# Adaptive-norm block with window and stick-breaking attention, gated projection and final norm

A Trainium2 kernel in Tile, and a series of changes to it. Each change is traced through the code, then its result is given.

The kernel handles the sequence in sections of 512 rows: it normalises and modulates `x`, splits it into two fp16 halves, and projects it with three matmul passes per contraction tile. `main` builds one list, `fill`, from chunk and V items, counted in units, and from input and output items, and attention groups are interleaved with it. TensorE accumulates in PSUM, ScalarE and VectorE evacuate and split, GpSimd takes part of the elementwise work, and the sync queue issues most loads and all transposing DMAs. Most tiles come from `Ring` objects that cycle through tags of one slot each, so a tile waits for the last access of the tile `n` allocations earlier. The region `self.wo` first stages fp32 columns of `w_ada`, and `setup_wo_items` later turns it into the gated fp16 halves of `w_out` that `o_items` reads.

## The inputs

The reference program's inputs, by name, type and shape:

~~~text
x: float32 [1, 4096, 1024]
c: float32 [1, 1024]
w_ada: float32 [1, 1024, 3072]
b_ada: float32 [1, 3072]
norm_g: float32 [1, 1024]
w_in: float32 [1, 1024, 3328]
sinks: float32 [1, 8]
w_out: float32 [1, 1024, 1024]
final_g: float32 [1024]
~~~

## The kernel

This version passes the check below. Parts that the changes do not touch are left out, as marked.

~~~python
from contextlib import ExitStack
import concourse.bass as bass
import concourse.tile as tile
from concourse import mybir
from concourse._compat import with_exitstack
F32 = mybir.dt.float32
F16 = mybir.dt.float16
BF16 = mybir.dt.bfloat16
I32 = mybir.dt.int32
U8 = mybir.dt.uint8
AF = mybir.ActivationFunctionType
ALU = mybir.AluOpType
PSUM = bass.MemoryType.PSUM
DRAM = bass.MemoryType.DRAM
D = 1024
KD = D // 128
NCH = 26
VCH = (8, 9, 10, 11, 21)
SBQ, SBK, SBV, SBG, SWQ, SWK, SWV, SWG = 0, 4, 8, 12, 16, 20, 21, 22
T = 512
NB = T // 128
EPS = 1e-6
HS = 16.0
WS = 1024.0
PROJ = 1.0 / (HS * WS)
YS = 1.0 / 16.0
OUTS = 1.0 / (YS * WS)
NEG = -1e30
OORD = (4, 5, 6, 7, 0, 1, 2, 3)
TICK = 5200.0
LAG, LAG2, TAIL = 8000.0, 3000.0, 2500.0
PASSES = ((0, 0), (0, 1), (1, 0))
REACH = 64
class Ring:
    def __init__(self, pool, n):
        self.pool, self.n, self.at = pool, n, {}
    def tile(self, shape, dtype, tag=None, name=None):
        if tag is None:
            return self.pool.tile(shape, dtype, name=name)
        i = self.at.get(tag, 0)
        self.at[tag] = i + 1
        return self.pool.tile(shape, dtype, tag=f"{tag}{i % self.n}", name=name)
class Kern:
    def __init__(self, tc, x, c, w_ada, b_ada, norm_g, w_in, sinks, w_out, final_g, out):
        self.tc, self.nc = tc, tc.nc
        self.x, self.c, self.w_ada, self.b_ada, self.norm_g = x[0], c, w_ada[0], b_ada, norm_g
        self.w_in, self.sinks, self.w_out, self.final_g, self.out = w_in[0], sinks, w_out[0], final_g, out[0]
        self.S = self.x.shape[0]
        self.NS = self.S // T
        self.general = False
    def open_const(self, ctx):
        tc, nc = self.tc, self.nc
        p = ctx.enter_context(tc.tile_pool(name="const", bufs=1))
        self.const = p
        d = ctx.enter_context(tc.tile_pool(name="dram", bufs=1, space=DRAM))
        self.wsc = {i: d.tile([128, KD, 2, 128], F16, name=f"wsc{i}") for i in range(NCH) if i not in VCH}
        self.ident = p.tile([128, 128], F32, name="ident")
        self.wo = p.tile([128, KD, 2, D], F16, name="wo")
        self.wv = p.tile([128, KD, 2, 640], F16, name="wv")
        self.bias = p.tile([128, 256], BF16, name="bias")
        self.d1 = p.tile([128, 4, 128 + REACH], U8, name="d1")
        self.ones = p.tile([128, 1], F32, name="ones")
        self.arow = d.tile([1, D], F32, name="arow")
        self.srow = d.tile([1, D], F32, name="srow")
        self.a16 = p.tile([128, KD], F32, name="a16")
        self.s16 = p.tile([128, KD], F32, name="s16")
        self.sink = p.tile([128, 8], F32, name="sink")
        self.nsink = p.tile([128, 8], F32, name="nsink")
        self.mh = p.tile([128, 1], F32, name="mh")
        self.alive = p.tile([128, 4], F32, name="alive")
    def open_work(self, ctx, sfx, bufs):
        self.P = {}
        for nm, n in bufs.items():
            kw = dict(space=PSUM) if nm in ("mm", "z", "pv") else {}
            self.P[nm] = Ring(ctx.enter_context(self.tc.tile_pool(name=nm + sfx, bufs=1, **kw)), n)
    def f32t(self):
        return self.P["f"].tile([128, D], F32, tag="f", name="f")
    def mm(self):
        return self.P["mm"].tile([128, 512], F32, tag="mm", name="mm")
    def setup_small(self):
        nc = self.nc
        P = self.P
        rows = P["f"].tile([40, 128], F32, tag="f", name="rows")
# ... lines 84 to 94 left out
        col = self.const.tile([128, 40], F32, name="col")
        nc.vector.tensor_copy(col, ps[:, 0:40])
        cond = self.const.tile([128, KD], F32, name="cond")
# ... lines 98 to 100 left out
    def mod_part(self, which, k, st):
        nc = self.nc
        acc = self.acc0
        ck = self.cond[:, k:k + 1]
        if k == 0:
            nc.vector.tensor_scalar(out=acc, in0=st, scalar1=ck, scalar2=None, op0=ALU.mult)
        else:
            nc.vector.scalar_tensor_tensor(out=acc, in0=st, scalar=ck, in1=acc, op0=ALU.mult, op1=ALU.add)
    def mod_load(self, which, k, st):
        self.nc.sync.dma_start(out=st, in_=self.w_ada[k * 128:(k + 1) * 128, which * D:(which + 1) * D])
    def bc(self, name):
        return self.P["bc"].tile([128, D], F32, tag="bc", name=name)
    def mod_cols(self, which):
        nc = self.nc
        ps = self.P["pv"].tile([128, 512], F32, tag="pv", name="modps")
        for j in range(KD):
            nc.tensor.matmul(out=ps[:, j:j + 1], lhsT=self.acc0[:, j * 128:(j + 1) * 128], rhs=self.ones[:, 0:1],
                             start=True, stop=True)
        mod = self.const.tile([128, KD], F32, name=f"mod{which}")
        o = 16 + which * KD
        nc.vector.tensor_tensor(out=mod, in0=ps[:, 0:KD], in1=self.col[:, o:o + KD], op=ALU.add)
        return mod
    def setup_x0(self):
        nc = self.nc
        stage = self.wo.rearrange("p m e n -> p m (e n)").bitcast(F32)
        xs = [self.x_load(self.x[b * 128:(b + 1) * 128, :]) for b in range(2)]
        for k in range(KD):
            self.mod_load(1, k, stage[:, k])
        xs += [self.x_load(self.x[b * 128:(b + 1) * 128, :]) for b in range(2, NB)]
        xT = self.P["hT"].tile([128, KD, T], F32, tag="hT", name="xT")
        hT = self.new_hT(0)
        for b in range(2):
            self.x_norm(xs[b], hT[:, b, 0])
        self.run_later(9)
        for k in range(KD):
            self.mod_part(1, k, stage[:, k])
            self.mod_load(0, k, stage[:, k])
        for b in range(2, NB):
            self.x_norm(xs[b], hT[:, b, 0])
        self.run_later(9)
        scale = self.mod_cols(1)
        nc.vector.tensor_scalar(out=self.a16, in0=scale, scalar1=1.0, scalar2=HS, op0=ALU.add, op1=ALU.mult)
        nc.vector.tensor_tensor(out=self.a16, in0=self.a16, in1=self.col[:, 8:16], op=ALU.mult)
        for k in range(KD):
            ps = self.mm()
            for b in range(NB):
                nc.tensor.transpose(ps[:, b * 128:(b + 1) * 128], xs[b][:, k * 128:(k + 1) * 128], self.ident)
            nc.scalar.activation(xT[:, k, :], ps, AF.Identity, scale=self.a16[:, k:k + 1])
        self.stage_load()
        self.stage_load()
        self.stage_load()
        for k in range(KD):
            self.mod_part(0, k, stage[:, k])
        shift = self.mod_cols(0)
        self.stage_split()
        nc.vector.tensor_scalar(out=self.s16, in0=shift, scalar1=HS, scalar2=None, op0=ALU.mult)
        for k in range(KD):
            xk = xT[:, k, :].rearrange("p (b t) -> p b t", t=128)
            nc.scalar.activation(hT[:, :, 0, k, :], xk, AF.Identity, bias=self.s16[:, k:k + 1])
            nc.vector.scalar_tensor_tensor(out=hT[:, :, 1, k, :], in0=xk, scalar=self.s16[:, k:k + 1],
                                           in1=hT[:, :, 0, k, :], op0=ALU.add, op1=ALU.subtract)
        for row, col in ((self.arow, self.a16), (self.srow, self.s16)):
            nc.sync.dma_start(out=row.rearrange("o (k p) -> p (o k)", p=128), in_=col)
    def new_hT(self, s):
        self.hT[s] = self.P["hT"].tile([128, NB, 2, KD, 128], F16, tag="hT", name="hT")
        return self.hT[s]
    def setup_masks(self):
        nc = self.nc
        nc.sync.dma_start(out=self.sink, in_=self.sinks.to_broadcast([128, 8]))
        nc.vector.tensor_scalar(out=self.nsink, in0=self.sink, scalar1=-1.0, scalar2=None, op0=ALU.mult)
        rel = self.P["nb"].tile([128, 256], F32, tag="nb", name="rel")
        nc.gpsimd.iota(rel, pattern=[[-1, 256]], base=128, channel_multiplier=1,
                       allow_small_or_imprecise_dtypes=True)
        nc.vector.tensor_scalar(out=self.bias, in0=rel, scalar1=-1.0, scalar2=None, op0=ALU.mult)
        nc.gpsimd.affine_select(out=self.bias, in_=self.bias, pattern=[[-1, 256]], compare_op=ALU.is_ge,
                                fill=NEG, base=128, channel_multiplier=1)
        nc.gpsimd.affine_select(out=self.bias, in_=self.bias, pattern=[[1, 256]], compare_op=ALU.is_ge,
                                fill=NEG, base=-1, channel_multiplier=-1)
        self.stick_ends(self.d1, REACH)
    def stick_ends(self, out, reach):
        nc = self.nc
        d1 = self.P["beta"].tile([128, 4, 128 + reach], F32, tag="beta", name="d1f")
        nc.gpsimd.memset(d1, 1.0)
        nc.gpsimd.affine_select(out=d1, in_=d1, pattern=[[0, 4], [1, 128 + reach]], compare_op=ALU.is_ge,
                                fill=0.0, base=-reach, channel_multiplier=-1)
        nc.vector.tensor_copy(out, d1)
    def setup_wo_items(self):
        nc = self.nc
        pool = self.P["yT"].pool
        half = lambda i, name: pool.tile([128, 512], F32, tag=f"yT{i}", name=name)
        gb = [half(8 + n, "gb") for n in range(2)]
        raw = self.wo.rearrange("p m e n -> p m (e n)").bitcast(F32)
        st = {}
        def gates(k):
            ck = self.cond[:, k:k + 1]
            for n in range(2):
                t = raw[:, k, n * 512:(n + 1) * 512]
                if k == 0:
                    nc.vector.tensor_scalar(out=gb[n], in0=t, scalar1=ck, scalar2=None, op0=ALU.mult)
                else:
                    nc.vector.scalar_tensor_tensor(out=gb[n], in0=t, scalar=ck, in1=gb[n], op0=ALU.mult, op1=ALU.add)
            self.later(4, lambda: nc.sync.dma_start(out=raw[:, k], in_=self.w_out[k * 128:(k + 1) * 128, :]))
        def bcast():
            for k in range(KD):
                sl = gb[k // 4][:, (k % 4) * 128:(k % 4 + 1) * 128]
                nc.vector.scalar_tensor_tensor(out=sl, in0=self.ident, scalar=self.col[:, 32 + k:33 + k], in1=sl,
                                               op0=ALU.mult, op1=ALU.add)
            ones = st["ones"] = half(10, "onesq")[:, 0:128]
            nc.vector.memset(ones, 1.0)
        def spread():
            pss = [self.mm(), self.mm()]
            for n in range(2):
                nc.tensor.matmul(out=pss[n], lhsT=st["ones"], rhs=gb[n], start=True, stop=True)
            for n in range(2):
                nc.vector.tensor_scalar(out=gb[n], in0=pss[n], scalar1=WS, scalar2=None, op0=ALU.mult)
        def wo(m):
            t = [half(10 + n, "wot") for n in range(2)]
            for n in range(2):
                nc.vector.tensor_tensor(out=t[n], in0=raw[:, m, n * 512:(n + 1) * 512], in1=gb[n], op=ALU.mult)
            self.later(2, lambda: halves(t, m))
        def halves(t, m):
            for n in range(2):
                sl = slice(n * 512, (n + 1) * 512)
                nc.scalar.activation(self.wo[:, m, 0, sl], t[n], AF.Copy)
                nc.gpsimd.tensor_tensor(out=self.wo[:, m, 1, sl], in0=t[n], in1=self.wo[:, m, 0, sl], op=ALU.subtract)
        return [lambda k=k: self.mod_load(2, k, raw[:, k]) for k in range(KD)] + \
            [lambda k=k: gates(k) for k in range(KD)] + [bcast, spread] + [lambda m=m: wo(m) for m in range(KD)]
    def stage_load(self):
        if self.spos[0] < len(self.sorder):
            c = self.sorder[self.spos[0]]
            self.spos[0] += 1
            st = self.f32t().rearrange("p (k n) -> p k n", n=128)
            self.nc.sync.dma_start(out=st, in_=self.w_in[:, c * 128:(c + 1) * 128].rearrange("(k p) n -> p k n", p=128))
            self.staged.append(st)
    def stage_split(self):
        nc = self.nc
        if self.spos[1] >= self.spos[0]:
            return
        c = self.sorder[self.spos[1]]
        self.spos[1] += 1
        st = self.staged.pop(0)
        if SBV <= c < SBV + 4:
            dst = self.wv[:, :, :, (c - SBV) * 128:(c - SBV + 1) * 128]
        elif c == SWV:
            dst = self.wv[:, :, :, 512:640]
        else:
            dst = self.wq[(0, c)] = self.P["w"].tile([128, KD, 2, 128], F16, tag="w", name="w")
        nc.scalar.activation(dst[:, :, 0, :], st, AF.Copy, scale=WS)
        nc.vector.scalar_tensor_tensor(out=dst[:, :, 1, :], in0=st, scalar=WS, in1=dst[:, :, 0, :],
                                       op0=ALU.mult, op1=ALU.subtract)
        if c not in VCH:
            self.later(4, lambda: nc.sync.dma_start(out=self.wsc[c][:], in_=dst))
    def w_prefetch(self, s, c):
        t = self.wq[(s, c)] = self.P["w"].tile([128, KD, 2, 128], F16, tag="w", name="w")
        self.nc.scalar.dma_start(out=t, in_=self.wsc[c][:])
    def load_fg(self):
        self.fg = self.bc("fg")
        self.nc.sync.dma_start(out=self.fg, in_=self.final_g.unsqueeze(0).to_broadcast([128, D]))
    def load_mod(self):
        self.ab, self.sb = self.bc("ab"), self.bc("sb")
        self.nc.sync.dma_start(out=self.ab, in_=self.arow.to_broadcast([128, D]))
        self.nc.sync.dma_start(out=self.sb, in_=self.srow.to_broadcast([128, D]))
    def rinv(self, ssq):
        nc = self.nc
        r = self.P["sm"].tile([128, 1], F32, tag="r", name="r")
        nc.gpsimd.tensor_scalar(out=r, in0=ssq, scalar1=1.0 / D, scalar2=EPS, op0=ALU.mult, op1=ALU.add)
        nc.gpsimd.tensor_tensor(out=r, in0=r, in1=self.mh, op=ALU.pow)
        return r
    def x_load(self, src):
        xt = self.f32t()
        self.nc.sync.dma_start(out=xt, in_=src)
        return xt
    def ssq(self, xt, junk):
        junk = junk.rearrange("p k t -> p (k t)").bitcast(BF16)
        ssq = self.P["sm"].tile([128, 1], F32, tag="ssq", name="ssq")
        self.nc.scalar.activation(junk, xt, AF.Square, accum_out=ssq)
        return self.rinv(ssq)
    def x_norm(self, xt, junk):
        r = self.ssq(xt, junk)
        self.later(2, lambda: self.nc.vector.tensor_scalar(out=xt, in0=xt, scalar1=r, scalar2=None, op0=ALU.mult))
    def later(self, n, fn):
        if self.general:
            fn()
        else:
            self.deferred.append([n, fn])
    def run_later(self, n=1):
        todo = self.deferred
        self.deferred = []
        for d in todo:
            d[0] -= n
            if d[0] <= 0:
                d[1]()
            else:
                self.deferred.append(d)
    def x_items(self, s, row0):
        nc = self.nc
        st = {}
        def load(b):
            if b == 0:
                self.load_mod()
            st[b] = self.x_load(self.x[bass.ds(row0 + b * 128, 128), :])
        def norm(b):
            xt = st[b]
            r = self.ssq(xt, self.hT[s][:, b, 0])
            self.later(2, lambda: modulate(xt, r))
        def modulate(xt, r):
            nc.vector.scalar_tensor_tensor(out=xt, in0=xt, scalar=r, in1=self.ab, op0=ALU.mult, op1=ALU.mult)
            nc.gpsimd.tensor_tensor(out=xt, in0=xt, in1=self.sb, op=ALU.add)
        def split(b):
            xt = st[b]
            hi = self.P["hi"].tile([128, D], F16, tag="hi", name="hi")
            lo = xt.bitcast(F16)[:, 0:D]
            nc.scalar.activation(hi, xt, AF.Copy)
            nc.gpsimd.tensor_tensor(out=lo, in0=xt, in1=hi, op=ALU.subtract)
            st[b] = (hi, lo)
        def turn(b):
            hl = st.pop(b)
            for e in range(2):
                nc.sync.dma_start_transpose(out=self.hT[s][:, b, e], in_=hl[e])
        return [[(0.0, lambda f=f, b=b: f(b)) for f in (load, norm, split, turn)] for b in range(NB)]
    def chunk_items(self, s, c, evac):
        nc = self.nc
        st = {}
        items = []
        def part(k0):
            if k0 == 0:
                st["ps"] = self.mm()
                self.advance_w(s)
            elif k0 == 4 and s == 0 and self.spos[1] < 13:
                self.advance_w(s)
            w, hT, ps = self.wq[(s, c)], self.hT[s], st["ps"]
            for k in range(k0, k0 + 2):
                for i, (a, b) in enumerate(PASSES):
                    nc.tensor.matmul(out=ps, lhsT=w[:, k, a, :], rhs=hT[:, :, b, k, :],
                                     start=(k == 0 and i == 0), stop=(k == KD - 1 and i == 2))
            if k0 == KD - 2:
                evac(ps)
                del self.wq[(s, c)]
        for k0 in range(0, KD, 2):
            items.append((1300.0, lambda k0=k0: part(k0)))
        return items
    def split_heads(self, ps, dst, scale=(PROJ, PROJ)):
        nc = self.nc
        a, b = scale
        nc.scalar.activation(dst[0:64, 0], ps[0:64], AF.Copy, scale=a)
        nc.scalar.activation(dst[64:128, 1], ps[64:128], AF.Copy, scale=b)
        nc.vector.scalar_tensor_tensor(out=dst[64:128, 0], in0=ps[0:64], scalar=a, in1=dst[0:64, 0],
                                       op0=ALU.mult, op1=ALU.subtract)
        nc.vector.scalar_tensor_tensor(out=dst[0:64, 1], in0=ps[64:128], scalar=b, in1=dst[64:128, 1],
                                       op0=ALU.mult, op1=ALU.subtract)
    def evac_q(self, s, pair):
        def f(ps):
            nc = self.nc
            t = self.P["q"].tile([128, 2, 2, T], F16, tag="q", name="q")
            h = 2 * (pair - 4)
            self.split_heads(ps, t[:, 0], (PROJ, PROJ) if pair < 4 else (PROJ * 2.0 ** (h - 2), PROJ * 2.0 ** (h - 1)))
            self.later(1, lambda: turn(t))
            self.q[(s, pair)] = t
        def turn(t):
            for a, b in ((0, 64), (64, 0)):
                self.nc.scalar.dma_start(out=t[a:a + 64, 1], in_=t[b:b + 64, 0])
        return f
    def evac_k(self, s, pair, pool):
        def f(ps):
            t = self.P[pool].tile([128, 2, T], F16, tag=pool, name=pool)
            self.split_heads(ps, t)
            self.k[(s, pair)] = t
        return f
    def evac_g(self, s, pair):
        def f(ps):
            nc = self.nc
            t = self.P["gs"].tile([128, T], F32, tag="gs", name="gs")
            nc.scalar.activation(t, ps, AF.Sigmoid, scale=PROJ)
            nc.vector.scalar_tensor_tensor(out=t, in0=ps, scalar=PROJ * YS / WS, in1=t, op0=ALU.mult, op1=ALU.mult)
            self.g[(s, pair)] = t
        return f
    def v_items(self, s, blk0):
        nc = self.nc
        st = {}
        def evac(ps, tb, cols):
            if tb not in st:
                st[tb] = self.v[blk0 + tb] = self.P["v"].tile([128, 2, 640], F16, tag="v", name="v")
            else:
                self.vready.add(blk0 + tb)
            t = st[tb]
            nc.scalar.activation(t[:, 0, cols], ps, AF.Copy, scale=PROJ)
            nc.vector.scalar_tensor_tensor(out=t[:, 1, cols], in0=ps, scalar=PROJ, in1=t[:, 0, cols],
                                           op0=ALU.mult, op1=ALU.subtract)
        def part(tb, k0):
            if k0 == 0:
                st["ps"] = self.mm()
            hT, ps = self.hT[s], st["ps"]
            for k in range(k0, k0 + 2):
                for i, (b, a) in enumerate(PASSES):
                    nc.tensor.matmul(out=ps, lhsT=hT[:, tb, b, k, :], rhs=self.wv[:, k, a, 0:512],
                                     start=(k == 0 and i == 0), stop=(k == KD - 1 and i == 2))
            if k0 == KD - 2:
                evac(ps, tb, slice(0, 512))
        def shared(tb):
            hT = self.hT[s]
            if tb == 0:
                st["sw"] = self.mm()
            ps = st["sw"][:, tb * 128:(tb + 1) * 128]
            for k in range(KD):
                for i, (b, a) in enumerate(PASSES):
                    nc.tensor.matmul(out=ps, lhsT=hT[:, tb, b, k, :], rhs=self.wv[:, k, a, 512:640],
                                     start=(k == 0 and i == 0), stop=(k == KD - 1 and i == 2))
            if tb == NB - 1:
                for b in range(NB):
                    evac(st["sw"][:, b * 128:(b + 1) * 128], b, slice(512, 640))
# ... lines 411 to 415 left out
    def att_s1(self, s, pair, g, st):
        nc = self.nc
        P = self.P
# ... lines 419 to 422 left out
        z = P["z"].tile([128, 4, 256], F32, tag="z", name="z")
        k0 = 0 if sw or self.general else 128 - REACH
        W = 256 - k0
# ... lines 426 to 445 left out
        if not sw:
            nb = P["nb"].tile([128, 4, W], F32, tag="nb", name="nb")
            be = P["beta"].tile([128, 4, W], F32, tag="beta", name="beta")
# ... lines 449 to 465 left out
        else:
            sp = P["nb"].tile([128, 4, 256], F32, tag="nb", name="sp")
            p = P["beta"].tile([128, 4, 256], F32, tag="beta", name="p")
            nm = P["sm"].tile([128, 4], F32, tag="nm", name="nm")
            sm = P["sm"].tile([128, 4], F32, tag="smm", name="smm")
            es = P["sm"].tile([128, 4], F32, tag="es", name="es")
# ... lines 472 to 497 left out
    def split_w(self, st):
        nc = self.nc
        w, k0 = st["w32"], st["k0"]
        t = st["w"] = self.P["w16"].tile([128, 2, D], F16, tag="w16", name="w16")
        t4 = t.rearrange("p e (u n) -> p e u n", n=256)
        hi, lo = t4[:, 0, :, k0:256], t4[:, 1, :, k0:256]
        if k0:
            nc.gpsimd.memset(t4[:, :, :, 0:k0], 0.0)
        nc.scalar.activation(hi, w, AF.Copy, scale=WS)
        nc.vector.scalar_tensor_tensor(out=lo, in0=w, scalar=WS, in1=hi, op0=ALU.mult, op1=ALU.subtract)
    def att_s2(self, st):
        wT = st["wT"] = self.P["wT"].tile([128, 2, KD, 128], F16, tag="wT", name="wT")
        for e in range(2):
            self.nc.sync.dma_start_transpose(out=wT[:, e], in_=st["w"][:, e, :])
    def att_s3(self, s, pair, g, st, blk0):
# ... lines 513 to 515 left out
        pv = self.P["pv"].tile([128, 256], F32, tag="pv", name="pv")
        b = blk0 + 2 * g
        for n, (vb, c0, c1, o0) in enumerate(((b, 128, 384, 0), (b - 1, 0, 128, 0), (b + 1, 384, 512, 128))):
            v = self.v[vb]
            for i, (a, e) in enumerate(PASSES):
                for h in range(2):
                    vc = 512 + (pair - 4) // 2 * 64 if sw else pair * 128 + h * 64
                    nc.tensor.matmul(out=pv[h * 64:(h + 1) * 64, o0:o0 + c1 - c0], lhsT=v[:, a, vc:vc + 64],
                                     rhs=wT[:, e, h, c0:c1], start=(n == 0 and i == 0), stop=(n == 2 and i == 2),
                                     skip_group_check=True)
        cols = slice(g * 256, (g + 1) * 256)
        if self.general and not sw:
            nc.vector.tensor_copy(self.acc[:, pair, cols], pv)
            return
        self.gate(s, pair, g, pv)
    def gate(self, s, pair, g, pv):
        nc = self.nc
        if g == 0:
            self.yT[(s, pair)] = self.P["yT"].tile([128, 2, T], F16, tag="yT", name="yT")
        y = self.yT[(s, pair)]
        cols = slice(g * 256, (g + 1) * 256)
        y32 = self.g[(s, pair)][:, cols]
        nc.vector.tensor_tensor(out=y32, in0=pv, in1=y32, op=ALU.mult)
        nc.vector.tensor_copy(y[:, 0, cols], y32)
        nc.gpsimd.tensor_tensor(out=y[:, 1, cols], in0=y32, in1=y[:, 0, cols], op=ALU.subtract)
    def o_items(self, s, tb, row0):
        nc = self.nc
        st = {}
        items = []
        rows = bass.ds(row0 + tb * 128, 128)
        def norm(xt):
            hi = self.P["hi"].tile([128, D], F16, tag="hi", name="junk")
            r = self.ssq(xt, hi.rearrange("p (k t) -> p k t", t=128))
            self.later(2, lambda: store(xt, r))
        def store(xt, r):
            nc.vector.scalar_tensor_tensor(out=xt, in0=xt, scalar=r, in1=self.fg, op0=ALU.mult, op1=ALU.mult)
            nc.sync.dma_start(out=self.out[rows, :], in_=xt)
        def part(n, ms):
            if n == 0 and ms[0] == OORD[0]:
                st["x"] = self.f32t()
                nc.sync.dma_start(out=st["x"], in_=self.x[rows, :])
            if ms[0] == OORD[0]:
                st[n] = self.mm()
            ps = st[n]
            for m in ms:
                y = self.yT[(s, m)]
                for i, (a, b) in enumerate(PASSES):
                    nc.tensor.matmul(out=ps, lhsT=y[:, a, tb * 128:(tb + 1) * 128],
                                     rhs=self.wo[:, m, b, n * 512:(n + 1) * 512],
                                     start=(m == OORD[0] and i == 0), stop=(m == OORD[-1] and i == 2))
            if ms[-1] == OORD[-1]:
                xt = st["x"]
                sl = slice(n * 512, (n + 1) * 512)
                nc.vector.scalar_tensor_tensor(out=xt[:, sl], in0=ps, scalar=OUTS, in1=xt[:, sl],
                                               op0=ALU.mult, op1=ALU.add)
                if n == 1:
                    self.later(1, lambda: norm(xt))
        items = []
        for n in range(2):
            groups = [OORD[0:2], OORD[2:4], OORD[4:6], OORD[6:7], OORD[7:8]]
            items.append([(650.0 * len(ms), lambda n=n, ms=ms: part(n, ms)) for ms in groups])
        return items
    def o_block(self, s, tb, row0):
        return [it for half in self.o_items(s, tb, row0) for it in half]
    def advance_w(self, s):
        if s == 0 and self.spos[1] < len(self.sorder):
            self.stage_load()
            self.stage_split()
        elif s != "G" and self.wpos < len(self.worder):
            self.w_prefetch(*self.worder[self.wpos])
            self.wpos += 1
    def main(self):
        nc = self.nc
        NS = self.NS
        self.hT, self.q, self.k, self.g, self.v, self.yT, self.wq = {}, {}, {}, {}, {}, {}, {}
        self.kp = [self.P["kp"].tile([128, 2, 128], F16, name=f"kp{i}") for i in range(5)]
        order = [SWK, SWG, SWG + 1, SWG + 2, SWQ, SWQ + 1, SWG + 3, SWQ + 2, SWQ + 3]
        for p in range(4):
            order += [SBK + p, SBQ + p, SBG + p]
        self.worder = [(s, c) for s in range(1, NS) for c in order]
        self.sorder = [SWK, SWG, SWG + 1, SWG + 2, SBV, SWQ, SBV + 1, SWQ + 1, SBV + 2, SWG + 3, SBV + 3, SWV] + order[7:]
        self.spos, self.staged = [0, 0], []
        self.wpos = 0
        self.vready, self.deferred = {-1}, []
        self.acc0 = self.bc("acc0")
        self.setup_small()
        self.setup_masks()
        for i in range(5):
            nc.gpsimd.memset(self.kp[i], 0.0)
        v0 = self.P["v"].tile([128, 2, 640], F16, tag="v", name="v")
        nc.gpsimd.memset(v0, 0.0)
        self.v[-1] = v0
        self.setup_x0()
        self.stage_load()
        self.stage_split()
        fill = []
        ticks = []
        self.groups = []
        extra = self.setup_wo_items()
        beat = [0]
        def add(items, after=-1):
            for ns, f in items:
                fill.append((ns, f, after))
                beat[0] += 1
                if extra and (beat[0] % 4 == 0 or 6 <= beat[0] < 20 and beat[0] % 2 == 0):
                    fill.append((0.0, extra.pop(0), -1))
        def pair_groups(s, pair):
            for g in range(2):
                self.groups.append((len(fill), s, pair, g))
        last_group = {}
        for s in range(NS):
            xi = self.x_items(s + 1, (s + 1) * T) if s + 1 < NS else []
            xat = {}
            o, e = (0, 4) if s else (9, 3)
            when = [[o + i + 3 * b for b in range(NB)] for i in (0, 1, 2, e)]
            for b, its in enumerate(xi):
                for i, it in enumerate(its):
                    xat.setdefault(when[i][b], []).append(it)
            unit = [0]
            def step(items, after=-1):
                add(items, after)
                add(xat.pop(unit[0], []))
                unit[0] += 1
            add([(0.0, lambda s=s: self.new_hT(s + 1))])
            step(self.chunk_items(s, SWK, self.evac_k(s, 4, "ksw")))
            for p in range(3):
                step(self.chunk_items(s, SWG + p, self.evac_g(s, 4 + p)))
            vi = self.v_items(s, s * NB)
            step(self.chunk_items(s, SWQ, self.evac_q(s, 4)))
            pair_groups(s, 4)
            nv = 5 if s else 3
            vo = [0, 1, 4, 2, 3]
            for i in vo[:nv]:
                step(vi[i])
            for p in range(1, 4):
# ... lines 651 to 653 left out
                pair_groups(s, 4 + p)
                if s > 0 and p == 1:
                    add([(0.0, self.load_fg)])
                if s > 0:
                    add(self.o_block(s - 1, p - 1, (s - 1) * T), last_group[s - 1])
                elif p < 3:
                    step(vi[vo[2 + p]])
            if s > 0:
                add(self.o_block(s - 1, 3, (s - 1) * T), last_group[s - 1])
            for p in range(4):
                chunks = [self.chunk_items(s, SBK + p, self.evac_k(s, p, "ksb")),
# ... lines 665 to 668 left out
                pair_groups(s, p)
            assert not extra and not xat, (len(extra), xat)
            last_group[s] = len(self.groups) - 1
        add([(0.0, self.load_fg)])
        for t0 in range(0, NB, 2):
            halves = [h for tb in (t0, t0 + 1) for h in self.o_items(NS - 1, tb, (NS - 1) * T)]
# ... lines 675 to 678 left out
        G = self.groups
# ... lines 680 to 699 left out
        def ready(t, i):
            g = t // 2
            if t % 2 == 0:
                return g >= len(G) or G[g][0] <= i
            if g >= 2:
                _, s, p, gg = G[g - 2]
                return (s * NB + 2 * gg + 1) in self.vready
            return True
# ... lines 708 to 730 left out
    def reach_flag(self):
        nc = self.nc
        m = self.P["sm"].tile([128, 1], F32, tag="ssq", name="am")
        nc.vector.tensor_reduce(out=m, in_=self.alive, op=ALU.max, axis=mybir.AxisListType.X)
        ps = self.P["pv"].tile([128, 512], F32, tag="pv", name="reach")
        nc.tensor.transpose(ps[0:1, 0:128], m, self.ident)
        nc.vector.tensor_reduce(out=m[0:1], in_=ps[0:1, 0:128], op=ALU.max, axis=mybir.AxisListType.X)
        self.flag = self.const.tile([1, 1], I32, name="flag")
        nc.vector.tensor_scalar(out=self.flag, in0=m[0:1], scalar1=0.0, scalar2=None, op0=ALU.is_gt)
    def older(self, qb, idx):
        nc = self.nc
        P = self.P
        kt = P["kv"].tile([128, 8, 128], F16, tag="ko", name="ko")
        vt = P["kv"].tile([128, 2, 512], F16, tag="vo", name="vo")
        nc.sync.dma_start(out=kt, in_=self.kd[bass.ds(idx, 1)].rearrange("o p h n -> (o p) h n"))
        nc.sync.dma_start(out=vt, in_=self.vd[bass.ds(idx, 1)].rearrange("o p j n -> (o p) j n"))
        z = P["z"].tile([128, 8, 128], F32, tag="z", name="zo")
# ... lines 748 to 751 left out
        st = {"w": P["w16"].tile([128, 2, D], F16, tag="w16", name="w16o")}
        for e in range(2):
            nb = P["nb"].tile([128, 4, 129], F32, tag="nb", name="nbo")
            be = P["beta"].tile([128, 4, 128], F32, tag="beta", name="beo")
            d1 = P["d1"].tile([128, 4, 129], F32, tag="d1", name="d1o")
# ... lines 757 to 773 left out
        pv = P["pv"].tile([128, 4, 128], F32, tag="pv", name="pvo")
# ... lines 775 to 782 left out
    def run_general(self, ctx):
        tc, nc = self.tc, self.nc
        NS = self.NS
# ... lines 786 to 788 left out
        dp = ctx.enter_context(tc.tile_pool(name="dramg", bufs=1, space=DRAM))
        nblk = NS * NB + 3
        self.kd = dp.tile([nblk, 128, 8, 128], F16, name="kd")
        self.vd = dp.tile([nblk, 128, 2, 512], F16, name="vd")
        gp = self.P["gp"]
        self.acc = gp.tile([128, 4, T], F32, name="acc")
        self.carry = gp.tile([128, NB, 8], F32, name="carry")
        self.bias0 = gp.tile([128, 256], BF16, name="bias0")
        self.d1 = gp.tile([128, 4, 256], U8, name="d1g")
        self.stick_ends(self.d1, 128)
        vprev = gp.tile([128, 2, 640], F16, name="vprev")
        self.kp = [self.P["kp"].tile([128, 2, 128], F16, name=f"kpg{i}") for i in range(5)]
# ... lines 801 to 804 left out
        zero = self.P["f"].tile([128, 1024], F16, tag="f", name="zero")
# ... lines 806 to 809 left out
        def run(items):
            for _, f in items:
                f()
        with tc.For_i(0, NS, 1) as s:
            self.hT, self.q, self.k, self.g, self.v, self.yT, self.wq = {}, {}, {}, {}, {}, {}, {}
            row0 = s * T
            def chunk(c, evac):
                self.w_prefetch("G", c)
                run(self.chunk_items("G", c, evac))
            def attend(pair):
                for g in range(2):
                    st = {}
                    self.att_s1("G", pair, g, st)
                    self.split_w(st)
                    self.att_s2(st)
                    self.att_s3("G", pair, g, st, 0)
# ... lines 826 to 839 left out
            for p in range(4):
                chunk(SBK + p, self.evac_k("G", p, "ksb"))
                kt = self.k[("G", p)]
                for tb in range(NB):
                    nc.sync.dma_start(
                        out=self.kd[bass.ds(s * NB + (tb + 3), 1), :, 2 * p:2 * p + 2, :].rearrange(
                            "o p h n -> (o p) h n"),
                        in_=kt[:, :, tb * 128:(tb + 1) * 128])
                chunk(SBQ + p, self.evac_q("G", p))
                chunk(SBG + p, self.evac_g("G", p))
                attend(p)
            with tc.For_i(0, s * NB + 2, 1) as jj:
                for qb in range(NB):
                    idx = nc.s_assert_within(s * NB - jj + (qb + 1), 0, NS * NB + 2,
                                             skip_runtime_bounds_check_because="jj is at most s * NB + 1")
                    self.older(qb, idx)
            for p in range(4):
                for g in range(2):
                    self.gate("G", p, g, self.acc[:, p, g * 256:(g + 1) * 256])
            self.load_fg()
            for tb in range(NB):
                run(self.o_block("G", tb, row0))
            nc.vector.tensor_copy(vprev, self.v[NB - 1])
            nc.vector.tensor_copy(self.bias0, self.bias)
BUFS = dict(f=4, hT=2, w=3, q=2, ksb=2, ksw=1, kp=1, v=5, nb=1, beta=1, w16=1, wT=2, gs=4, hi=2, bc=2, yT=12, sm=2,
            mm=4, z=1, pv=2)
def finish(tc, kn):
    reach = tc.nc.values_load(kn.flag[0:1, 0:1], min_val=0, max_val=1)
    with tc.If(reach > 0):
        with ExitStack() as gctx:
            kn.run_general(gctx)
@with_exitstack
def body(ctx, tc, x, c, w_ada, b_ada, norm_g, w_in, sinks, w_out, final_g, out):
    kn = Kern(tc, x, c, w_ada, b_ada, norm_g, w_in, sinks, w_out, final_g, out)
    kn.open_const(ctx)
    with ExitStack() as wctx:
        kn.open_work(wctx, "", BUFS)
        with tc.manual_schedule():
            kn.main()
    finish(tc, kn)
_INS = ["x", "c", "w_ada", "b_ada", "norm_g", "w_in", "sinks", "w_out", "final_g"]
def kernel(**inputs):
    import numpy as _np
    import concourse.bacc as _bacc
    from concourse.bass_utils import run_bass_kernel_spmd as _run
    nc = _bacc.Bacc("TRN2", target_bir_lowering=False, num_devices=1)
    arrays, args = {}, []
    for name in _INS:
        a = _np.ascontiguousarray(inputs[name])
        arrays[f"in_{name}_dram"] = a
        args.append(nc.dram_tensor(f"in_{name}_dram", a.shape, mybir.dt.from_np(a.dtype), kind="ExternalInput").ap())
    args.append(nc.dram_tensor("out_0_dram", tuple(inputs["x"].shape), F32, kind="ExternalOutput").ap())
    with tile.TileContext(nc) as tc:
        body(tc, *args)
    r = _run(nc, [arrays], core_ids=[0])
    return r.results[0]["out_0_dram"]
~~~

## The check

Each version is built for the chip and then run in the instruction-level simulator with its race detector on. The run must end, and the outputs must be finite and agree with the reference within bounds. A version can fail by a data race (a PSUM bank conflict among them), a semaphore race, a deadlock, NaN or inf, wrong values, a read of memory that it has not written, or a refusal by the build. The simulator fills memory that was never written with NaN and refuses most reads of bytes that still belong to an earlier tile. Tile gives a tile its slot at its first write; tiles of one tag take their slots in the order in which the code first writes them, while other ready work may be reordered; a deadlock over slots is found when the kernel is built.

## Change 1, to the kernel above

~~~diff
--- before.py
+++ after.py
@@ -151,6 +151,7 @@
         self.stage_load()
         for k in range(KD):
             self.mod_part(0, k, stage[:, k])
+            self.mod_load(2, k, stage[:, k])
         shift = self.mod_cols(0)
         self.stage_split()
         nc.vector.tensor_scalar(out=self.s16, in0=shift, scalar1=HS, scalar2=None, op0=ALU.mult)
@@ -223,8 +224,7 @@
                 sl = slice(n * 512, (n + 1) * 512)
                 nc.scalar.activation(self.wo[:, m, 0, sl], t[n], AF.Copy)
                 nc.gpsimd.tensor_tensor(out=self.wo[:, m, 1, sl], in0=t[n], in1=self.wo[:, m, 0, sl], op=ALU.subtract)
-        return [lambda k=k: self.mod_load(2, k, raw[:, k]) for k in range(KD)] + \
-            [lambda k=k: gates(k) for k in range(KD)] + [bcast, spread] + [lambda m=m: wo(m) for m in range(KD)]
+        return [lambda k=k: gates(k) for k in range(KD)] + [bcast, spread] + [lambda m=m: wo(m) for m in range(KD)]
     def stage_load(self):
         if self.spos[0] < len(self.sorder):
             c = self.sorder[self.spos[0]]
@@ -315,6 +315,7 @@
             st[b] = (hi, lo)
         def turn(b):
             hl = st.pop(b)
+            self.turned.add((s, b) if s != "G" else None)
             for e in range(2):
                 nc.sync.dma_start_transpose(out=self.hT[s][:, b, e], in_=hl[e])
         return [[(0.0, lambda f=f, b=b: f(b)) for f in (load, norm, split, turn)] for b in range(NB)]
@@ -544,8 +545,9 @@
         items = []
         rows = bass.ds(row0 + tb * 128, 128)
         def norm(xt):
-            hi = self.P["hi"].tile([128, D], F16, tag="hi", name="junk")
-            r = self.ssq(xt, hi.rearrange("p (k t) -> p k t", t=128))
+            at = s if self.general else min(s + 2, self.NS)
+            assert (at, NB - 1) not in self.turned
+            r = self.ssq(xt, self.hT[at][:, NB - 1, 0])
             self.later(2, lambda: store(xt, r))
         def store(xt, r):
             nc.vector.scalar_tensor_tensor(out=xt, in0=xt, scalar=r, in1=self.fg, op0=ALU.mult, op1=ALU.mult)
@@ -594,7 +596,7 @@
             order += [SBK + p, SBQ + p, SBG + p]
         self.worder = [(s, c) for s in range(1, NS) for c in order]
         self.sorder = [SWK, SWG, SWG + 1, SWG + 2, SBV, SWQ, SBV + 1, SWQ + 1, SBV + 2, SWG + 3, SBV + 3, SWV] + order[7:]
-        self.spos, self.staged = [0, 0], []
+        self.spos, self.staged, self.turned = [0, 0], [], set()
         self.wpos = 0
         self.vready, self.deferred = {-1}, []
         self.acc0 = self.bc("acc0")
@@ -617,7 +619,7 @@
             for ns, f in items:
                 fill.append((ns, f, after))
                 beat[0] += 1
-                if extra and (beat[0] % 4 == 0 or 6 <= beat[0] < 20 and beat[0] % 2 == 0):
+                if extra and beat[0] >= 20 and beat[0] % 4 == 0:
                     fill.append((0.0, extra.pop(0), -1))
         def pair_groups(s, pair):
             for g in range(2):
@@ -626,8 +628,8 @@
         for s in range(NS):
             xi = self.x_items(s + 1, (s + 1) * T) if s + 1 < NS else []
             xat = {}
-            o, e = (0, 4) if s else (9, 3)
-            when = [[o + i + 3 * b for b in range(NB)] for i in (0, 1, 2, e)]
+            o = 1 if s else 8
+            when = [[o + i + 3 * b for b in range(NB)] for i in (0, 1, 2, 5)]
             for b, its in enumerate(xi):
                 for i, it in enumerate(its):
                     xat.setdefault(when[i][b], []).append(it)
@@ -876,6 +878,7 @@
         kn.open_work(wctx, "", BUFS)
         with tc.manual_schedule():
             kn.main()
+        print("FREE", __import__("concourse.tile").tile.free_sbuf_bytes_per_partition(tc))
     finish(tc, kn)
 _INS = ["x", "c", "w_ada", "b_ada", "norm_g", "w_in", "sinks", "w_out", "final_g"]
 def kernel(**inputs):
~~~

The change issues the gate-column loads of `w_ada` inside `setup_x0`, starts the `extra` items at beat 20, shifts the `x_items` schedule, moves the junk output of the output norm from `hi` into `hT`, and prints free SBUF. Two things are to be checked: whether `hT[at][:, NB - 1, 0]` holds no needed data when `norm` writes it, and whether `raw[:, k]` holds the gate columns when `gates(k)` reads it.

In `main`, `norm` writes block 3 of `hT[min(s + 2, self.NS)]`. `turn` records every block it fills, and `assert (at, NB - 1) not in self.turned` admits the junk only before `turn(3)` overwrites that block; the first place holds. `stage` and `raw` are views of `self.wo`. `mod_load(2, k, stage[:, k])` follows the last `mod_part` that reads row `k`, and nothing rewrites it before `gates(k)`; the second holds.

The third place is ring `f`, four tags of one slot each. In section 0, `o = 8` puts `load(0)` after unit 8, `load(1)` after unit 11 and `turn(0)` after unit 13. Units 9 to 13 are `vi[2]`, `vi[3]` and three chunks, and each chunk calls `stage_load` once. With `load(1)` that is four `f32t()` calls, and the fourth, in unit 13, needs block 0's slot.

Block 0's tile is held until `turn(0)` reads `lo`. Both DMAs are issued on `nc.sync`, and `tc.manual_schedule()` around `kn.main()` keeps each engine's instructions in the order written. The load blocks the `turn(0)` that would free it. `att_s2` transposes queue behind, so the one `w16` slot stays held too.

Verdict: it deadlocks.

Result: the version deadlocked.

~~~text
DeadlockException: Deadlock detected!
Tile f_1172 (needed by I-1173, InstDMACopy from kernel.py::233) is waiting for a slot of tag 'f0' of pool 'f' (bufs=1); all of that tag's slots are held by f_871.
Tile w16_1302 (needed by I-1303, InstActivation from kernel.py::507) is waiting for a slot of tag 'w160' of pool 'w16' (bufs=1); all of that tag's slots are held by w16_1163.
If the tiles on a line above must be live at the same time, raise bufs= for their tag or give some of them another tag.
  line 895, in kernel: with tile.TileContext(nc) as tc:
~~~

## Change 2, to the kernel above

~~~diff
--- before.py
+++ after.py
@@ -223,8 +223,7 @@
                 sl = slice(n * 512, (n + 1) * 512)
                 nc.scalar.activation(self.wo[:, m, 0, sl], t[n], AF.Copy)
                 nc.gpsimd.tensor_tensor(out=self.wo[:, m, 1, sl], in0=t[n], in1=self.wo[:, m, 0, sl], op=ALU.subtract)
-        return [lambda k=k: self.mod_load(2, k, raw[:, k]) for k in range(KD)] + \
-            [lambda k=k: gates(k) for k in range(KD)] + [bcast, spread] + [lambda m=m: wo(m) for m in range(KD)]
+        return [lambda k=k: gates(k) for k in range(KD)] + [bcast, spread] + [lambda m=m: wo(m) for m in range(KD)]
     def stage_load(self):
         if self.spos[0] < len(self.sorder):
             c = self.sorder[self.spos[0]]
@@ -315,6 +314,7 @@
             st[b] = (hi, lo)
         def turn(b):
             hl = st.pop(b)
+            self.turned.add((s, b) if s != "G" else None)
             for e in range(2):
                 nc.sync.dma_start_transpose(out=self.hT[s][:, b, e], in_=hl[e])
         return [[(0.0, lambda f=f, b=b: f(b)) for f in (load, norm, split, turn)] for b in range(NB)]
@@ -544,8 +544,9 @@
         items = []
         rows = bass.ds(row0 + tb * 128, 128)
         def norm(xt):
-            hi = self.P["hi"].tile([128, D], F16, tag="hi", name="junk")
-            r = self.ssq(xt, hi.rearrange("p (k t) -> p k t", t=128))
+            at = s if self.general else min(s + 2, self.NS)
+            assert (at, NB - 1) not in self.turned
+            r = self.ssq(xt, self.hT[at][:, NB - 1, 0])
             self.later(2, lambda: store(xt, r))
         def store(xt, r):
             nc.vector.scalar_tensor_tensor(out=xt, in0=xt, scalar=r, in1=self.fg, op0=ALU.mult, op1=ALU.mult)
@@ -594,7 +595,7 @@
             order += [SBK + p, SBQ + p, SBG + p]
         self.worder = [(s, c) for s in range(1, NS) for c in order]
         self.sorder = [SWK, SWG, SWG + 1, SWG + 2, SBV, SWQ, SBV + 1, SWQ + 1, SBV + 2, SWG + 3, SBV + 3, SWV] + order[7:]
-        self.spos, self.staged = [0, 0], []
+        self.spos, self.staged, self.turned = [0, 0], [], set()
         self.wpos = 0
         self.vready, self.deferred = {-1}, []
         self.acc0 = self.bc("acc0")
@@ -617,7 +618,7 @@
             for ns, f in items:
                 fill.append((ns, f, after))
                 beat[0] += 1
-                if extra and (beat[0] % 4 == 0 or 6 <= beat[0] < 20 and beat[0] % 2 == 0):
+                if extra and beat[0] >= 20 and beat[0] % 4 == 0:
                     fill.append((0.0, extra.pop(0), -1))
         def pair_groups(s, pair):
             for g in range(2):
@@ -626,8 +627,8 @@
         for s in range(NS):
             xi = self.x_items(s + 1, (s + 1) * T) if s + 1 < NS else []
             xat = {}
-            o, e = (0, 4) if s else (9, 3)
-            when = [[o + i + 3 * b for b in range(NB)] for i in (0, 1, 2, e)]
+            o = 1 if s else 8
+            when = [[o + i + 3 * b for b in range(NB)] for i in (0, 1, 2, 5)]
             for b, its in enumerate(xi):
                 for i, it in enumerate(its):
                     xat.setdefault(when[i][b], []).append(it)
@@ -876,6 +877,7 @@
         kn.open_work(wctx, "", BUFS)
         with tc.manual_schedule():
             kn.main()
+        print("FREE", __import__("concourse.tile").tile.free_sbuf_bytes_per_partition(tc))
     finish(tc, kn)
 _INS = ["x", "c", "w_ada", "b_ada", "norm_g", "w_in", "sinks", "w_out", "final_g"]
 def kernel(**inputs):
~~~

The change drops the `mod_load(2, ...)` items from `setup_wo_items`, starts the remaining `extra` items at beat 20, shifts the `x_items` schedule, moves the output norm's junk from `hi` into `hT`, and prints free SBUF. Two things are to be checked: whether `hT[at][:, NB - 1, 0]` holds no needed data when `norm` writes it, and whether `raw[:, k]` holds the gate columns of `w_ada` when `gates(k)` reads it.

The junk goes to block 3 of `hT[at]`; in `main`, `assert (at, NB - 1) not in self.turned` rejects a junk write after `turn(3)` has filled that block, so the first place holds. At the second, `raw` is `self.wo`, last written by `mod_load(0, ...)`. No `mod_load(2, ...)` remains, so `gates` reads shift columns. That fault would give wrong numbers, but only in a kernel that has been built.

The build meets ring `f` first: four tags, one slot each. With `o = 8` in section 0, block 0 of section 1's `x` is loaded after unit 8 and turned after unit 13 (offset 5). Between them come `load(1)` and three chunk units, each with one `stage_load`; `vi[2]` and `vi[3]` fill the other two units. The fourth tile, in unit 13, needs block 0's tag.

That slot is released only when `turn(0)` has read `lo`. `stage_load` and `turn` both issue on `nc.sync`, and `tc.manual_schedule()` keeps the order written, so the waiting load stands in front of the transpose it waits for. The transposes of `att_s2` are stuck behind it as well, and `split_w` never regains the single `w16` slot.

Verdict: it deadlocks.

Result: the version deadlocked.

~~~text
DeadlockException: Deadlock detected!
Tile f_1164 (needed by I-1165, InstDMACopy from kernel.py::232) is waiting for a slot of tag 'f0' of pool 'f' (bufs=1); all of that tag's slots are held by f_863.
Tile w16_1294 (needed by I-1295, InstActivation from kernel.py::506) is waiting for a slot of tag 'w160' of pool 'w16' (bufs=1); all of that tag's slots are held by w16_1155.
If the tiles on a line above must be live at the same time, raise bufs= for their tag or give some of them another tag.
  line 894, in kernel: with tile.TileContext(nc) as tc:
~~~

## Change 3, to the kernel above

~~~diff
--- before.py
+++ after.py
@@ -617,7 +617,7 @@
             for ns, f in items:
                 fill.append((ns, f, after))
                 beat[0] += 1
-                if extra and (beat[0] % 4 == 0 or 6 <= beat[0] < 20 and beat[0] % 2 == 0):
+                if extra and beat[0] >= 20 and beat[0] % 4 == 0:
                     fill.append((0.0, extra.pop(0), -1))
         def pair_groups(s, pair):
             for g in range(2):
~~~

The change makes `add` insert the `setup_wo_items` work only from the twentieth beat on, at every fourth beat, in place of the earlier and denser start. Two things are to be checked: whether all of `extra` is placed before section 0 reaches `assert not extra and not xat`, and whether `self.wo` is complete and tags `yT8` to `yT11` are released before section 1 needs them.

`setup_wo_items` returns 8 + 8 + 2 + 8 = 26 items, so beats 20, 24, and so on place the last at beat 120. Section 0 adds one `new_hT`, 21 chunks of four items (84), sixteen `part` and four `shared` calls for V, and sixteen `x_items` entries: 121 beats. `extra` is empty at the assertion.

`gates(k)` falls at beat 52 + 4k and `wo(k)` at 92 + 4k, 40 beats apart. `split(b)` stands one unit after `norm(b)` and needs the `modulate` that `later(2, ...)` defers, so two counts pass within a unit. The `w_out` load, deferred by four, is therefore issued long before `wo(k)` reads `raw`.

`wo(7)` is the last reader of `gb`, in section 0, and its `halves` run by unit 2 of section 1. Section 0's eight pairs take `yT0` to `yT7`. Section 1's first pair takes `yT8`, and its group index in `G` follows unit 4. `o_block(0, 0, ...)` reads `self.wo` only after eleven units of section 1. Every write and release precedes its user.

Verdict: it passes the check.

Result: the version passed the check.

## Change 4, to the kernel above

~~~diff
--- before.py
+++ after.py
@@ -223,8 +223,7 @@
                 sl = slice(n * 512, (n + 1) * 512)
                 nc.scalar.activation(self.wo[:, m, 0, sl], t[n], AF.Copy)
                 nc.gpsimd.tensor_tensor(out=self.wo[:, m, 1, sl], in0=t[n], in1=self.wo[:, m, 0, sl], op=ALU.subtract)
-        return [lambda k=k: self.mod_load(2, k, raw[:, k]) for k in range(KD)] + \
-            [lambda k=k: gates(k) for k in range(KD)] + [bcast, spread] + [lambda m=m: wo(m) for m in range(KD)]
+        return [lambda k=k: gates(k) for k in range(KD)] + [bcast, spread] + [lambda m=m: wo(m) for m in range(KD)]
     def stage_load(self):
         if self.spos[0] < len(self.sorder):
             c = self.sorder[self.spos[0]]
~~~

The change removes the eight `mod_load(2, k, raw[:, k])` items from the list that `setup_wo_items` returns, so that the list begins with the `gates` items. Two things are to be checked: whether each `w_out` load that `gates` defers is issued before `wo(m)` reads `raw[:, m]`, and whether `raw[:, k]` holds the gate columns of `w_ada` when `gates(k)` reads it.

Without the loads the list has 18 items: eight `gates`, `bcast`, `spread`, eight `wo`. `add` places `gates(0)` at beat 4 and `wo(0)` at beat 28, `gates(7)` at 18 and `wo(7)` at 56. The `w_out` load is deferred by `later(4, ...)`; a deferral of two ends within one unit, since `split(b)` needs `modulate` one unit after `norm(b)`. At least 24 beats are enough, so the load is issued first and the first place holds.

`raw` in `setup_wo_items` and `stage` in `setup_x0` are the same view of `self.wo`. Its writers before `gates` are `mod_load(1, k, ...)` and then `mod_load(0, k, ...)`; no call with `which` = 2 remains. `raw[:, k]` therefore holds columns 0 to 1023 of `w_ada`, the shift columns, instead of 2048 to 3071.

`gates` sums the conditioning against those columns, and `bcast` adds the gate bias `self.col[:, 32 + k:33 + k]`. `wo` then scales every row of `w_out` by this mixture. All bytes are written and finite and every access is ordered, so neither the simulator nor its race detector raises anything and the output projection is simply scaled by a wrong gate.

Verdict: it gives wrong values.

Result: the version gave wrong values.

~~~text
output 0 (1, 4096, 1024): relative error 1.353e+00 (under 2e-2 is asked for); farthest at (0, 1809, 742): -1733.0689697265625 for 1575.2091064453125
~~~
